# A change to a kernel

A Trainium2 kernel in raw Bass. Each change is traced through the code before it is run; then its result is given, and at the end why.

## The inputs

From the reference program:

~~~python
D_MODEL = 1024
BATCH = 1
SEQ = 512
DEPTH = 1
HEAD_DIM = 64
NSA_HEADS = 8
NSA_KV_GROUPS = 2
SWA_HEADS = 8
SWA_KV_GROUPS = 2
FOX_HEADS = 8
MIX_WIDTH = 8 * HEAD_DIM
N_BRANCH = 3
Q_BLOCK = 128
CMP_LEN = 32
CMP_STRIDE = 16
CMP_HIDDEN = 256
SLC_LEN = 64
SLC_TOPK = 8
NSA_WINDOW = 256
SWA_WINDOW = 128
N_BUCKETS = 32
MAX_DISTANCE = 128
D_FF = 256 * ((8 * D_MODEL // 3 + 255) // 256)
CONV_WIDTH = 3
RMS_EPS = 1e-6
NEG_INF = -1e30
FORCE_SCORE = 1e9
N_QK_GAINS = 6
KV_A = NSA_KV_GROUPS * HEAD_DIM
KV_B = SWA_KV_GROUPS * HEAD_DIM
IN_SPLITS = (
    ('a_q', NSA_HEADS * HEAD_DIM), ('a_kc', KV_A), ('a_vc', KV_A), ('a_ks', KV_A), ('a_vs', KV_A),
    ('a_kw', KV_A), ('a_vw', KV_A), ('a_gate', NSA_HEADS * 3),
    ('b_q', SWA_HEADS * HEAD_DIM), ('b_k', KV_B), ('b_v', KV_B),
    ('c_q', FOX_HEADS * HEAD_DIM), ('c_k', FOX_HEADS * HEAD_DIM), ('c_v', FOX_HEADS * HEAD_DIM),
    ('c_f', FOX_HEADS),
    ('merge', N_BRANCH * D_MODEL),
)
DEPTH_2 = 2
def setup_inputs(seed=0):
    out = dict(first_inputs(seed))
    for name, value in second_inputs(seed + 1).items():
        if name != "x":
            out[name + "_2"] = value
    return out
def setup_inputs(seed=0):
    import zlib
    import numpy as np
    out = dict(_drawn_inputs(seed))
    spreads = {}
    factors = {'qk_gain': 2.922,
     'sinks': 7.727,
     'conv_b': 3.78,
     'b_ada_2': 2.752,
     'q_scale_2': 8.0,
     'k_scale_2': 8.0,
     'sgu_ln_g_2': 25.069,
     'sgu_ln_b_2': 25.059,
     'b_spatial_2': 25.528,
     'w_branch_a_2': 3.224}
    for name, (base, spread) in spreads.items():
        noise = np.random.default_rng([zlib.crc32(name.encode()), seed]).standard_normal(out[name].shape)
        drawn = base * np.exp(spread * noise) if base else spread * noise
        out[name] = jnp.asarray(drawn.astype(out[name].dtype))
    for name, factor in factors.items():
        out[name] = (out[name] * factor).astype(out[name].dtype)
    return out
~~~

## The kernel

This version passes the check below. Parts that the changes do not touch are left out, as marked.

~~~python
from contextlib import ExitStack
import numpy as np
import concourse.bass as bass
from concourse import mybir
F32 = mybir.dt.float32
R32 = mybir.dt.float32r
ACT = mybir.ActivationFunctionType
ALU = mybir.AluOpType
AX = mybir.AxisListType
P = 128
T = 512
TT = T // P
D = 1024
DK = D // P
HD = 64
# ... lines 16 to 24 left out
LAYERS = 2
# ... lines 26 to 30 left out
SMALL = 4 * DK + 2
# ... lines 32 to 41 left out
    ident = np.eye(P, dtype=np.float32)
    block = ((p // HD) == (c // HD)).astype(np.float32)
# ... lines 44 to 75 left out
    before = (np.arange(P)[:, None] < np.arange(P)[None, :]).astype(np.float32)
    count = np.broadcast_to(np.arange((T // P + 1) * P, dtype=np.float32), (P, (T // P + 1) * P))
# ... lines 78 to 83 left out
    side = np.arange(P) // HD
    n_rows = 2 * MAX_NORMED
    norm = np.zeros((P, NORM_W), np.float32)
# ... lines 87 to 94 left out
        self.sem, self.n, self.eng = sem, 0, eng
# ... lines 96 to 99 left out
class Program:
    def __init__(self, nc, dram):
        self.nc, self.dram, self.previous, self.stages = nc, dram, None, 0
    def sb(self, ctx, name, shape, dtype=F32):
        return ctx.enter_context(self.nc.sbuf_tensor(f"{name}_{self.stages}", shape, dtype))
    def ps(self, ctx, name, shape):
        return ctx.enter_context(self.nc.psum_tensor(f"{name}_{self.stages}", shape, F32))
    def stage(self, *names, pool_dma=()):
        return Stage(self, names, pool_dma)
# ... lines 109 to 114 left out
        self.prog, self.names, self.pool_dma = prog, names + pool_dma, pool_dma
# ... lines 116 to 120 left out
        self.block = nc.Block()
        block = self.block.__enter__()
        before = self.prog.previous
        if before is not None and before.sems:
            @block.sync
            def _(sp):
                for name, sem in zip(before.names, before.sems):
                    if name not in before.pool_dma:
                        sp.sem_clear(sem)
        if before is not None and before.pool_dma:
            @block.gpsimd
            def _(pool):
                for name, sem in zip(before.names, before.sems):
                    if name in before.pool_dma:
                        pool.dma_reset(range(sem.num, sem.num + 1))
                        pool.sem_clear(sem)
# ... lines 137 to 147 left out
        self.loaded = [ctx.enter_context(prog.nc.semaphore(f"weights_loaded_{i}")) for i in range(slots)]
# ... lines 149 to 158 left out
    def slot(self, c, k, n, at=0):
        return self.mem[:, c % self.slots, at:at + k * n].rearrange("p (k n) -> p k n", k=k)
    def run_ahead(self, sp, end):
        for c in range(self.issued, min(end + self.slots, len(self.chunks))):
            if c >= self.slots:
                sp.wait_ge(self.used, c - self.slots + 1)
            for at, k, n, part, src in self.chunks[c]:
                sp.dma_start(self.slot(c, k, n, at)[part], src).then_inc(self.loaded[c % self.slots], 16)
        self.issued = max(self.issued, min(end + self.slots, len(self.chunks)))
# ... lines 168 to 172 left out
class Split:
    SEMS = ("hi_ready", "lo_ready", "piece_used")
    BUFFERS = 3
    def __init__(self, prog, ctx, ring, pieces):
        self.ring, self.pieces = ring, pieces
        self.hi = prog.sb(ctx, "pieces_hi", [P, self.BUFFERS, 4, P], R32)
        self.lo = prog.sb(ctx, "pieces_lo", [P, self.BUFFERS, 4, P], R32)
# ... lines 180 to 183 left out
        chunk, view, leaves = self.pieces[i]
# ... lines 185 to 189 left out
        chunk, view, leaves = self.pieces[i]
        dve.wait_ge(s["hi_ready"], i + 1)
        hi, lo = [self.like(view, x[:, i % self.BUFFERS, :, :]) for x in (self.hi, self.lo)]
# ... lines 193 to 204 left out
class Modulation:
    def __init__(self, prog, ctx, cond, first, end, buffers):
        self.buffers = buffers
        self.prog, self.cond, self.first, self.end = prog, cond, first, end
# ... lines 209 to 211 left out
        self.bank = prog.ps(ctx, "ada_sums", [P, 4 * (end - first)])
        self.loaded = [ctx.enter_context(prog.nc.semaphore(f"ada_loaded_{first}_{i}")) for i in range(self.buffers)]
        self.row = ctx.enter_context(prog.nc.semaphore(f"ada_row_{first}"))
        self.summed = ctx.enter_context(prog.nc.semaphore(f"ada_summed_{first}"))
# ... lines 216 to 251 left out
        cols = slice(4 * self.first, 4 * self.end)
        with prog.stage("biased") as (block, s):
            @block.tensor
            def _(pe):
                self.sum_columns(pe, self.all_rows)
            @block.vector
            def _(dve):
                dve.wait_ge(self.summed, self.end - self.first)
                dve.tensor_tensor(mod[:, cols], self.bank[:, :], small[:, cols], ALU.add).then_inc(s["biased"], 1)
                if self.end == ADA * LAYERS:
                    dve.wait_ge(s["biased"], 1)
                    for l in range(LAYERS):
                        for scale in (SCALE1, SCALE2):
                            part = mod[:, 6 * DK * l + scale:6 * DK * l + scale + DK]
                            dve.tensor_scalar(part, part, 1.0, None, ALU.add)
        with prog.stage("none") as (block, s):
            @block.sync
            def _(sp):
                for sem in self.loaded + [self.row, self.summed]:
                    sp.sem_clear(sem)
def split_pair(prog, ctx):
    return [prog.sb(ctx, name, [P, DK, T], R32) for name in ("h_hi", "h_lo")]
def split_tiles(prog, src, hi, lo):
    with prog.stage("hi_ready") as (block, s):
        @block.scalar
        def _(act):
            for k in range(src.shape[1]):
                act.copy(hi[:, k, :], src[:, k, :]).then_inc(s["hi_ready"], 1)
        @block.vector
        def _(dve):
            for k in range(src.shape[1]):
                dve.wait_ge(s["hi_ready"], k + 1)
                dve.tensor_tensor(lo[:, k, :], src[:, k, :], hi[:, k, :].bitcast(F32), ALU.subtract)
def rows(w, k=DK):
    return w.rearrange("(k p) n -> p k n", p=P)
def vectors(prog, ring, groups, also=()):
    nc = prog.nc
    with ExitStack() as ctx:
        lines = prog.sb(ctx, "lines", [P, len(groups), P])
        bank = prog.ps(ctx, "lines_turned", [P, len(groups), P])
        with prog.stage("loaded", "also_loaded", "turned") as (block, s):
            @block.sync
            def _(sp):
                for i, (dst, views) in enumerate(groups):
                    for at, count, cols, view in views:
                        sp.dma_start(lines[at:at + count, i, cols], view).then_inc(s["loaded"], 16)
                for dst, src in also:
                    sp.dma_start(dst, src).then_inc(s["also_loaded"], 16)
                if ring:
                    ring.run_ahead(sp, 0)
                if also:
                    sp.wait_ge(s["also_loaded"], 16 * len(also))
            @block.tensor
            def _(pe):
                pe.wait_ge(s["loaded"], 16 * sum(len(views) for dst, views in groups))
                for i, (dst, views) in enumerate(groups):
                    n = dst.shape[-1]
                    last = pe.transpose(bank[:, i, 0:n], lines[0:n, i, :], prog.ident[0:n, 0:n])
                last.then_inc(s["turned"], 1)
            @block.vector
            def _(dve):
                dve.wait_ge(s["turned"], 1)
                for i, (dst, views) in enumerate(groups):
                    dve.tensor_copy(dst, bank[:, i, 0:dst.shape[-1]])
def as_rows(view):
    return view.rearrange("(k p) -> k p", p=P)
ALL, LEFT, RIGHT = slice(0, P), slice(0, HD), slice(HD, P)
# ... lines 319 to 322 left out
        root = prog.sb(ctx, "root", [P, T])
        rstd = prog.sb(ctx, "rstd", [P, T])
# ... lines 325 to 327 left out
            def _(act):
                for k in range(DK):
                    if k >= 2:
                        act.wait_ge(s["summed"], k - 1)
                    act.activation(sq[:, k % 2, :], src[:, k, :], ACT.Square).then_inc(s["squared"], 1)
                act.wait_ge(s["summed"], DK)
                act.activation(root[:, :], total[:, :], ACT.Sqrt, bias=prog.eps[:, 0:1],
                               scale=1.0 / D).then_inc(s["root_ready"], 1)
            @block.tensor
            def _(pe):
                for k in range(DK):
                    pe.wait_ge(s["squared"], k + 1)
                    pe.matmul(total[:, :], prog.ones[:, :], sq[:, k % 2, :], start=(k == 0),
                              stop=(k == DK - 1)).then_inc(s["summed"], 1)
            @block.vector
            def _(dve):
                dve.wait_ge(s["root_ready"], 1)
                dve.reciprocal(rstd[:, :], root[:, :]).then_inc(s["rstd_ready"], 1)
                dve.wait_ge(s["rstd_ready"], 1)
                for k in range(DK):
                    dve.scalar_tensor_tensor(out=dst[:, k, :], in0=src[:, k, :], scalar=gain[:, k:k + 1],
                                             in1=rstd[:, :], op0=ALU.mult, op1=ALU.mult)
def transpose_tiles(prog, jobs, pieces=1):
# ... lines 351 to 358 left out
            def _(pe):
                for j, (sources, dst) in enumerate(jobs):
                    if j >= 4:
                        pe.wait_ge(s["emptied_dve"] if j % 2 == 0 else s["emptied_act"], (j - 4) // 2 + 1)
                    for i, src in enumerate(sources):
                        last = pe.transpose(banks[:, j % 4, i * P:(i + 1) * P], src, prog.ident[:, :])
                    last.then_inc(s["turned"], 1)
            @block.vector
            def _(dve):
                for j in range(0, len(jobs), 2):
                    dve.wait_ge(s["turned"], j + 1)
                    dve.tensor_copy(jobs[j][1], bank(j)).then_inc(s["emptied_dve"], 1)
            @block.scalar
            def _(act):
                for j in range(1, len(jobs), 2):
                    act.wait_ge(s["turned"], j + 1)
                    act.copy(jobs[j][1], bank(j)).then_inc(s["emptied_act"], 1)
# ... lines 376 to 380 left out
        last = 0
# ... lines 382 to 391 left out
def project_heads(prog, ring, tiles, h, end, normed, turned, tables=(), forget=None, sinks=None):
# ... lines 393 to 397 left out
        root = prog.sb(ctx, "root", [n_rows, T])
        rstd = prog.sb(ctx, "rstd", [n_rows, T])
        gather = prog.gather
# ... lines 401 to 411 left out
        made = [BiasTables(prog, ctx, line, dst, group, reach, i) for i, (dst, group, reach) in enumerate(tables)]
        side = prog.stage(*Split.SEMS, "emptied_dve", "emptied_act", "squared", "summed", "root_ready", "rstd_ready",
                          "spread_ready", "normed", "turned", "kept", *BiasTables.names(len(made)), *Forget.SEMS,
                          "sinks_loaded")
# ... lines 416 to 431 left out
                def _(pool):
                    forget.clear_rows(pool, s)
# ... lines 434 to 547 left out
        self.prog, self.tables, self.group, self.order = prog, tables, group, order
        self.width = tables.shape[2]
        self.first = 1 + (H + 2) * order
# ... lines 551 to 568 left out
        view = scratch[:, P - 1:P - 1 + P * (L_TAB - 1)].rearrange("h (p c) -> p h c", c=L_TAB - 1)
# ... lines 570 to 593 left out
class Forget:
    SEMS = ("bias_loaded", "logs_ready", "rows_clear", "rows_step")
    def __init__(self, prog, ctx, f, left, right):
        self.prog, self.f, self.left, self.right = prog, f, left, right
# ... lines 598 to 605 left out
    def logs(self, act, s, step):
# ... lines 607 to 617 left out
        elif step == 3:
            act.wait_ge(s["logs_ready"], 3)
            act.activation(work[:, 1, :], work[:, 1, :], ACT.Ln, bias=1.0).then_inc(s["logs_ready"], 1)
    def rows(self, dve, s, step):
        work, left, right, minus, prog = self.work, self.left, self.right, self.minus, self.prog
        if step == 0:
            dve.wait_ge(s["logs_ready"], 4)
            dve.wait_ge(s["rows_clear"], 2)
            dve.scalar_tensor_tensor(out=work[:, 2, :], in0=work[:, 0, :], scalar=0.0, in1=work[:, 1, :], op0=ALU.min,
                                     op1=ALU.subtract).then_inc(s["rows_step"], 1)
# ... lines 628 to 631 left out
        elif step == 2:
            dve.wait_ge(s["rows_step"], 2)
            dve.tensor_copy(left[HD:HD + H, :], left[0:H, :]).then_inc(s["rows_step"], 1)
        elif step in (3, 4):
# ... lines 636 to 638 left out
            dve.tensor_scalar(minus[hi, :], left[lo, :], -1.0, None, ALU.mult).then_inc(s["rows_step"], 1)
# ... lines 640 to 649 left out
def attention(prog, units, oT):
    nc = prog.nc
    with ExitStack() as ctx:
# ... lines 653 to 661 left out
        with prog.stage("scores_ready", "logits_ready", "probs_ready", "scaled", "turned_ready", "probsT_ready",
# ... lines 663 to 666 left out
            def _(pe):
# ... lines 668 to 686 left out
                def weigh(p):
                    x = units[2 * p]
                    m, cols = x["tile"]
# ... lines 690 to 710 left out
            def _(act):
                def exponentials(u):
# ... lines 713 to 718 left out
                    act.activation(prob[:, u % 6, 0:x["n"]], prob[:, u % 6, 0:x["n"]], ACT.Exp,
                                   bias=low[:, u % 8:u % 8 + 1], scale=-1.0,
# ... lines 721 to 735 left out
            def _(dve):
                link = Chain(s["dve_step"], dve)
                def logits(u):
# ... lines 739 to 743 left out
                    bias = prog.zeros[:, 0:x["n"]] if x["bias"] is None else x["bias"]
# ... lines 745 to 747 left out
                def scale(u):
# ... lines 749 to 774 left out
def unit(q, k, n, v, tile, opens, closes, bias=None, extra=None, sink=None, minus_sink=None, factor=None, first=True,
         last=True):
# ... lines 777 to 780 left out
def first_chunks(d):
# ... lines 782 to 787 left out
    def add(name, *parts):
        out.setdefault(name, len(chunks))
        at, listed = 0, []
        for view in parts:
            k, n = view.shape[1], view.shape[2]
            listed.append((at, k, n, ALL, view))
# ... lines 794 to 809 left out
                rows(wb[b], 4)[:, :, m * P:(m + 1) * P])
    for m in range(2):
        add("w_out", wo[:, :, m * 512:(m + 1) * 512])
    for part in range(2):
        for m in range(part * FH, (part + 1) * FH, 2):
            cols = slice(m * P, min(m + 2, (part + 1) * FH) * P)
            add(f"ffn_{part}", wg[:, :, cols], wu[:, :, cols])
# ... lines 817 to 822 stand in the diff
    with ExitStack() as ctx:
        ada_small = prog.sb(ctx, "ada_small", [P, 6 * DK * LAYERS + DK])
        pos = late[:, 0:32].rearrange("p (w l) -> p w l", w=2)
        cond = ada_small[:, 6 * DK * LAYERS:6 * DK * LAYERS + DK]
        ring = Ring(prog, ctx, chunks, 3, 32 * P)
        small = prog.sb(ctx, "small", [P, 6 + 2 * DK + 4 * FT])
        at_norm, at_taps = 6, 6 + 2 * DK
        gains = small[:, 0:6]
        norm_mix, norm_ffn = small[:, at_norm:at_norm + DK], small[:, at_norm + DK:at_taps]
        conv_w = small[:, at_taps:at_taps + 3 * FT].rearrange("p (i f) -> p i f", i=3)
        conv_b = small[:, at_taps + 3 * FT:at_taps + 4 * FT]
        with ExitStack() as mixers:
            oT = prog.sb(mixers, "oT", [P, 3, 4, T])
            h = split_pair(prog, mixers)
            heads = mixers.enter_context(ExitStack())
# ... lines 838 to 853 stand in the diff
                     (at_taps + 3 * FT, FT, ALL, as_rows(d["conv_b"][0]))]
                    + [(at_taps + i * FT, FT, ALL, as_rows(d["conv_w"][0, i])) for i in range(3)])
            second = (ada_small[:, :], [(6 * DK * l, 6 * DK, ALL, as_rows(d["b_ada_2"][l])) for l in range(LAYERS)]
                      + [(6 * DK * LAYERS, DK, ALL, as_rows(d["c_2"][0]))])
            third = (late[:, :],
                     [(16 * which, 16, ALL, d["cmp_pos"][0, which].rearrange("(l two) d -> l (two d)", two=2))
                      for which in range(2)]
                     + [(32 + l * SMALL + i * DK, DK, ALL, as_rows(d[name][l])) for l in range(LAYERS) for i, name in
# ... lines 862 to 885 stand in the diff
                mixer_b(prog, ring, at, h, oT, gains, tables_b)
            mixer_c(prog, ring, at, h, oT, gains)
            heads.close()
            with ExitStack() as merged:
                ada = Modulation(prog, merged, cond, 0, ADA_MERGE, 2)
                y = [prog.sb(merged, name, [P, DK, T], R32) for name in ("y_hi", "y_lo")]
                merge_branches(prog, ring, at["merge"], h, oT, y, 3, ada)
                residual_product(prog, ring, at["w_out"], y, xT, ada=ada)
                ada.finish(prog, mod, ada_small)
        with ExitStack() as ffn:
            h = split_pair(prog, ffn)
            with ExitStack() as whole:
                hT = prog.sb(whole, "hT_ffn", [P, DK, T])
                norm_model(prog, xT, norm_ffn, hT)
                split_tiles(prog, hT, *h)
            ada = Modulation(prog, ffn, cond, ADA_MERGE, ADA * LAYERS, 3)
            for part in range(2):
                conv_ffn(prog, ring, at, part, h, xT, conv_w, conv_b, ada)
            ada.finish(prog, mod, ada_small)
        with prog.stage("none") as (block, s):
            @block.sync
            def _(sp):
                ring.clear(sp)
WHOLE = slice(0, T)
def feature_tiles(ring, chunk, stride, start, dst):
    w = ring.slot(chunk, DK, stride)
    return [(chunk, w[:, :, start + i * P:start + (i + 1) * P], [(ALL, WHOLE, dst[:, i, :])])
            for i in range(dst.shape[1])]
def twin_tiles(ring, chunk, stride, start, dst, shifted=False):
# ... lines 915 to 923 left out
def mixer_a(prog, ring, at, h, oT, gains, pos, tables_b):
    nc, d = prog.nc, prog.dram
    with ExitStack() as ctx:
# ... lines 927 to 953 left out
        for m in range(H // 2):
            for t in range(TT):
                tile = (m, slice(t * P, (t + 1) * P))
                for branch in range(3):
                    for h in (2 * m, 2 * m + 1):
                        g, side = h // 4, half(h)
# ... lines 960 to 963 left out
                        if branch == 0:
                            n = (t + 1) * P
                            units.append(unit(query, kT[side, 0, g, 0:n], n,
                                              [(P, v_tok[:, j, g * HD:(g + 1) * HD]) for j in range(t + 1)], tile,
                                              bias=tables[:, h, T - n:T], factor=gate, **ends))
                        elif branch == 1:
                            j0 = max(0, t - 2)
                            n = (t + 1 - j0) * P
                            units.append(unit(query, kT[side, 1, g, j0 * P:j0 * P + n], n,
                                              [(P, w_tok[:, j, g * HD:(g + 1) * HD]) for j in range(j0, t + 1)], tile,
                                              bias=near[:, h, :] if t >= 2 else tables[:, h, T - n:T], factor=gate,
                                              **ends))
                        else:
                            n = 7 + 8 * t
                            first = 415 - P * t
                            units.append(unit(query, kcT[side, g, 0:n], n, [(n, vc[0:n, g, :])], tile,
                                              bias=tables[:, h, first:first + 16 * (n - 1) + 1:16],
                                              factor=factors[:, h:h + 1] if t == 0 else gate, **ends))
        attention(prog, units, oT[:, 0, :, :])
def compress(prog, ring, at, cT, kcT, vc, pos, gain, tables, near, w_tok, factors):
    nc, d = prog.nc, prog.dram
    with ExitStack() as ctx:
# ... lines 986 to 993 left out
        root = prog.sb(ctx, "root", [n_rows, 2 * N_CMP])
        rstd = prog.sb(ctx, "rstd", [n_rows, 2 * N_CMP])
        total = prog.ps(ctx, "total", [P, T])
        with prog.stage("loaded", "window_ready", "hidden_ready", "gelu_ready", "keys_made", "out_ready", "keys_ready",
                        "squared", "summed", "root_ready", "rstd_ready", "spread_ready") as (block, s):
            @block.sync
            def _(sp):
                for which in range(2):
                    sp.dma_start(w2[:, which, :, :], rows(d["cmp_w2"][0, which], 2)).then_inc(s["loaded"], 16)
                ring.run_ahead(sp, at["cmp_w1"] + 2)
            @block.tensor
            def _(pe):
                pe.wait_ge(s["loaded"], 32)
# ... lines 1007 to 1027 left out
                first = n_rows - 2
# ... lines 1029 to 1041 left out
            def _(dve):
# ... lines 1043 to 1059 left out
                dve.reciprocal(rstd[:, :], root[:, :]).then_inc(s["rstd_ready"], 1)
# ... lines 1061 to 1066 left out
            def _(act):
# ... lines 1068 to 1076 left out
                act.activation(root[:, :], total[0:n_rows, 0:2 * N_CMP], ACT.Sqrt, bias=prog.eps[0:n_rows, 0:1],
                               scale=1.0 / HD).then_inc(s["root_ready"], 1)
# ... lines 1079 to 1138 left out
def merge_branches(prog, ring, c0, h, oT, y, n_branch, ada=None):
# ... lines 1140 to 1147 left out
        whole = [oT[:, m // 4, m % 4, :] for m in range(DK)]
# ... lines 1149 to 1161 left out
            def _(sp):
                ring.run_ahead(sp, c0 + n)
# ... lines 1164 to 1254 left out
def residual_product(prog, ring, c0, y, xT, factor=None, ada=None):
# ... lines 1256 to 1265 left out
            def _(sp):
                ring.run_ahead(sp, c0 + 2)
            @block.tensor
            def _(pe):
                for m in range(DK):
                    if m >= 4:
                        pe.wait_ge(s["added"], m - 3)
                    for half in range(2):
                        split.product(pe, s, 2 * m + half, banks[:, m % 4, :], *y, 4 * half, half == 0, half == 1)
                    if ada:
                        ada.sum_columns(pe, ADA_B + ADA_C * (m - 1))
            @block.scalar
            def _(act):
                for i in range(2 * DK):
                    if ada and i % 2 == 0:
                        ada.load(act, ADA_B + ADA_C * (i // 2 - 1))
                    split.round(act, s, i)
# ... lines 1283 to 1322 left out
                def _(sp):
                    ring.run_ahead(sp, c0 + (FH + 1) // 2)
                @block.tensor
                def _(pe):
                    for m in range(FH):
                        for j, bank in enumerate((gate_ps, up_ps)):
                            if m >= 2:
                                pe.wait_ge(s["conv_ready"] if j == 0 else s["hid_ready"], m - 1)
                            for half in range(2):
                                split.product(pe, s, 4 * m + 2 * j + half, bank[:, m % 2, :], h_hi, h_lo, 4 * half,
                                              half == 0, half == 1)
                        ada.sum_columns(pe, ada_up + ADA_D * (m - 1))
# ... lines 1335 to 1413 left out
                def _(sp):
                    ring.run_ahead(sp, c1 + DK // 2)
                @block.tensor
                def _(pe):
                    for m in range(DK):
                        if m >= 4:
                            pe.wait_ge(s["added"], m - 3)
                        for j, k in enumerate(starts):
                            split.product(pe, s, n * m + j, banks[:, m % 4, :], hid_hi, hid_lo, k, j == 0, j == n - 1)
                        ada.sum_columns(pe, ada_down + ADA_D * (m - 1))
                @block.scalar
                def _(act):
                    for i in range(n * DK):
                        if i % n == 0:
                            ada.load(act, ada_down + ADA_D * (i // n - 1))
                        split.round(act, s, i)
# ... lines 1430 to 1445 left out
EXPERTS, TOP, GROUPS, TOP_GROUPS = 64, 8, 8, 4
# ... lines 1447 to 1459 left out
        at, listed = 0, []
        for view in parts:
# ... lines 1462 to 1479 left out
class Experts:
    WHOLE, FIRST, SECOND = range(3)
# ... lines 1482 to 1563 left out
        whole = prog.sb(ctx, "h_whole", [P, 2, T])
        vT = prog.sb(ctx, "vT_s", [P, T])
        sq = prog.sb(ctx, "squares", [P, 2, T])
        root = prog.sb(ctx, "root", [n_rows, T])
        rstd = prog.sb(ctx, "rstd", [n_rows, T])
        turned_sin = prog.sb(ctx, "rotated", [P, T])
        affine = prog.sb(ctx, "affine", [P, 2, SGU])
        stats = prog.sb(ctx, "stats", [P, TT, 6])
        moments = prog.sb(ctx, "moments", [P, TT, 4])
# ... lines 1573 to 1591 left out
        gains = [qk[:, 1:2]] + [qk[:, 0:1]] * 4
# ... lines 1593 to 1611 left out
            def _(pool):
                pool.memset(prog.zeros[:, :], 0.0)
# ... lines 1614 to 1825 left out
            def _(sp):
                sp.dma_start(w_s[:, :, :], d["w_spatial_2"][l].rearrange("g i j -> i g j")).then_inc(s["loaded"], 16)
                sp.dma_start(b_s[:, :], d["b_spatial_2"][l]).then_inc(s["loaded"], 16)
                sp.dma_start(pairs[:, :], d["cst_pairs"]).then_inc(s["loaded"], 16)
# ... lines 1830 to 1851 left out
            def _(act):
                for j in range(2):
                    act.wait_ge(s["turned"], j + 1)
                    act.copy(w_sT[:, 4 * j:4 * j + 4, :].rearrange("p g i -> p (g i)"), turned[:, j, :]).then_inc(s["w_ready"], 1)
# ... lines 1856 to 1872 left out
        hT = prog.sb(ctx, "hT_e", [P, DK, T])
# ... lines 1874 to 1877 left out
        stats = prog.sb(ctx, "stats", [P, TT, 2, 6])
        moments = prog.sb(ctx, "moments", [P, TT, 2])
        root = prog.sb(ctx, "root", [P, TT])
        rstd = prog.sb(ctx, "rstd", [P, TT, 2])
# ... lines 1882 to 1884 left out
        groups = prog.sb(ctx, "group_scores", [P, TT, 2 * GROUPS])
# ... lines 1886 to 1898 left out
        cols = prog.sb(ctx, "cols", [P, 20])
# ... lines 1900 to 1902 left out
        before, index = prog.before, prog.index
# ... lines 1904 to 1919 left out
            def _(pool):
                pool.memset(passes.x[:, :, :], 0.0).then_inc(s["cleared"], 1)
                last_token = pool.to_reg(T - 1)
                pool.wait_ge(s["cleared"], 1)
                pool.wait_ge(s["stored"], 16)
                for b in range(2):
                    pool.wait_ge(s["read_noted"], b + 1)
                    pool.sem_inc(s["go"], 1)
                    passes.gather(prog, pool, b, last_token).then_inc(passes.gathered[b], 16)
            @block.sync
            def _(sp):
                for j in range(2):
                    sp.dma_start(shared_up[:, j, :, :], rows(experts.shared[j])).then_inc(s["shared_loaded"], 16)
                sp.dma_start(shared_down[:, :, :], rows(experts.shared[2], 2)).then_inc(shared_down_loaded, 16)
                sp.wait_ge(s["h_copied"], 2 * TT)
                sp.dma_start(d["tokens"].rearrange("(t p) n -> p t n", p=P), h_tok[:, :, :]).then_inc(s["stored"], 16)
                sp.wait_ge(s["plan_ready"], 1)
                experts.first_loads(sp, plan)
                sp.wait_ge(s["stored"], 16)
# ... lines 1939 to 1945 left out
                def back(k):
                    if k >= 2:
                        pe.wait_ge(s["x_made"], k - 1)
                    for t in range(TT):
                        last = pe.transpose(banks[:, k % 2, t * P:(t + 1) * P], rows_hat[:, t, k * P:(k + 1) * P],
                                            prog.ident[:, :])
                    last.then_inc(s["back_made"], 1)
# ... lines 1953 to 2201 left out
def routed_experts(prog, experts, passes, seat, info, plan, base):
    nc, d = prog.nc, prog.dram
    with ExitStack() as ctx:
# ... lines 2205 to 2207 left out
        xT = prog.sb(ctx, "x_turned", [P, 2, DK, P])
# ... lines 2209 to 2217 left out
        with prog.stage("matched", "found", "noted", "read_noted", "turned", "copied_dve", "copied_act",
# ... lines 2219 to 2379 left out
            def _(act):
                def copy(r, b):
                    j = 2 * r + b
                    act.wait_ge(s["turned"], j + 1)
                    if past(r, 1):
                        all_waited(act, up_made[b], r)
                    act.copy(xT[:, b, 4:8, :].rearrange("p k n -> p (k n)"), turn_ps[:, 1, :]).then_inc(s["copied_act"], 1)
                def silu(r, b):
# ... lines 2388 to 2391 left out
                    act.activation(gated[:, b, :], up_ps[:, b, 0:FF], ACT.Silu).then_inc(s["silu_ready"], 1)
                def copy_hidden(r, b):
# ... lines 2394 to 2397 left out
                    act.copy(hidT[:, b, :], hid_ps[:, 0:FF]).then_inc(s["hid_copied"], 1)
                def weigh(r, b):
# ... lines 2400 to 2404 left out
                    act.activation(y[:, b, 512:1024], y_ps[:, 1, :], ACT.Copy,
                                   scale=share[:, bass.ds(j, 1)]).then_inc(s["y_act"], 1)
# ... lines 2407 to 2429 left out
            def _(dve):
# ... lines 2431 to 2444 left out
                def copy(r, b):
                    j = 2 * r + b
                    dve.wait_ge(s["turned"], j + 1)
                    if past(r, 1):
                        all_waited(dve, up_made[b], r)
                    dve.tensor_copy(xT[:, b, 0:4, :].rearrange("p k n -> p (k n)"),
                                    turn_ps[:, 0, :]).then_inc(s["copied_dve"], 1)
# ... lines 2452 to 2503 left out
def combine(prog, shared_down, hid, shared_loaded, xT, factor, gain, shift, rows_of_norm, out):
# ... lines 2505 to 2507 left out
    with ExitStack() as ctx:
        rows_sb = prog.sb(ctx, "rows_sb", [P, 2 * TT, half_r, D])
        rows_hat = prog.sb(ctx, "rows_hat", [P, 2, D])
        stats = prog.sb(ctx, "stats", [P, TT, 2, 6])
        moments = prog.sb(ctx, "moments", [P, TT, 2])
        root = prog.sb(ctx, "root", [P, TT])
        rstd = prog.sb(ctx, "rstd", [P, TT, 2])
# ... lines 2515 to 2518 left out
        with prog.stage(*[f"loaded_{j}" for j in range(2 * TT)], "halved", "paired", "turned", "updated", "rows_made",
# ... lines 2520 to 2546 left out
            def _(pe):
# ... lines 2548 to 2562 left out
                def forward(t):
                    if t >= 1:
                        pe.wait_ge(s["normalised"], 2 * t)
                    for m in range(DK):
                        pe.wait_ge(s["updated"], DK * t + m + 1)
                        last = pe.transpose(banks[:, 4 + m // 4, (m % 4) * P:(m % 4 + 1) * P], xT[:, m, tile(t)],
                                            prog.ident[:, :])
                        if m % 4 == 3:
                            last.then_inc(s["rows_made"], 1)
                def back(t):
                    if out is not None:
                        return
                    for m in range(DK):
# ... lines 2576 to 2579 left out
                        last = pe.transpose(banks[:, 6 + m // 4, (m % 4) * P:(m % 4 + 1) * P],
                                            rows_hat[:, t % 2, m * P:(m + 1) * P], prog.ident[:, :])
                        if m % 4 == 3:
                            last.then_inc(s["backed"], 1)
                pe.wait_ge(shared_loaded, 16)
                shared(0)
                shared(1)
                add(0, 0)
                add(0, 1)
                for t in range(1, TT):
# ... lines 2590 to 2598 stand in the diff
            def _(act):
                for t in range(TT):
                    act.wait_ge(s["moments_ready"], t + 1)
                    act.activation(root[:, t:t + 1], moments[:, t, 1:2], ACT.Sqrt,
                                   bias=prog.ln_eps[:, 0:1]).then_inc(s["root_ready"], 1)
                    act.wait_ge(s["offset_ready"], t + 1)
                    if out is not None and t >= 2:
                        act.wait_ge(s["finished"], t - 1)
                    for side in range(2):
                        act.activation(rows_hat[:, t % 2, side * 512:(side + 1) * 512], banks[:, 4 + side, :],
                                       ACT.Identity, bias=rstd[:, t, 1:2],
                                       scale=rstd[:, t, 0:1]).then_inc(s["normalised"], 1)
                    if out is None:
                        for m in range(DK if t < TT - 1 else 4):
                            if m % 4 == 0:
                                act.wait_ge(s["backed"], 2 * t + m // 4 + 1)
                            act.activation(xT[:, m, tile(t)], banks[:, 6 + m // 4, (m % 4) * P:(m % 4 + 1) * P],
                                           ACT.Identity, bias=shift[:, m:m + 1],
                                           scale=gain[:, m:m + 1]).then_inc(s["applied"], 1)
            def finish_rows(eng, t, scaled, finished, n):
                eng.wait_ge(s["normalised"], 2 * t + 2)
                eng.tensor_tensor(done_rows[:, t, :], rows_hat[:, t % 2, :], norm_rows[:, 0, :],
                                  ALU.mult).then_inc(s[scaled], 1)
                eng.wait_ge(s[scaled], n)
                eng.tensor_tensor(done_rows[:, t, :], done_rows[:, t, :], norm_rows[:, 1, :],
# ... lines 2624 to 2626 left out
                def _(pool):
                    pool.wait_ge(s["norm_loaded"], 32)
                    for t in range(TT - 1):
                        finish_rows(pool, t, "scaled", "finished", t + 1)
            @block.vector
            def _(dve):
# ... lines 2633 to 2639 left out
                def update(t):
                    for m in range(DK):
                        if m % 4 == 0:
                            dve.wait_ge(s["turned"], DK * (2 * t + 1) + m + 4)
                        dve.scalar_tensor_tensor(out=xT[:, m, tile(t)], in0=sums(t, m), scalar=factor[:, m:m + 1],
                                                 in1=xT[:, m, tile(t)], op0=ALU.mult, op1=ALU.add).then_inc(s["updated"], 1)
                def row_stats(t):
                    for side in range(2):
                        dve.wait_ge(s["rows_made"], 2 * t + side + 1)
                        dve.bn_stats(stats[:, t, side, :], banks[:, 4 + side, :]).then_inc(s["stats_ready"], 1)
                    dve.wait_ge(s["stats_ready"], 2 * t + 2)
                    dve.bn_aggr(moments[:, t, :],
                                stats[:, t, :, :].rearrange("p a n -> p (a n)")).then_inc(s["moments_ready"], 1)
                def row_scale(t):
                    dve.wait_ge(s["moments_ready"], t + 1)
                    dve.wait_ge(s["root_ready"], t + 1)
                    dve.reciprocal(rstd[:, t, 0:1], root[:, t:t + 1]).then_inc(s["rstd_ready"], 1)
                    dve.wait_ge(s["rstd_ready"], t + 1)
                    dve.scalar_tensor_tensor(out=rstd[:, t, 1:2], in0=moments[:, t, 0:1], scalar=-1.0,
                                             in1=rstd[:, t, 0:1], op0=ALU.mult, op1=ALU.mult).then_inc(s["offset_ready"], 1)
# ... lines 2660 to 2684 left out
        prog.before, prog.count, prog.index, prog.limits, prog.steps, prog.behind, prog.absent, prog.turns = [
            lists[:, sum(LISTS[0:i]):sum(LISTS[0:i + 1])] for i in range(len(LISTS))]
# ... lines 2687 to 2701 left out
                    prog.gather = prog.sb(heads, "gather", [P, SELECT_2])
                    prog.rope = prog.sb(heads, "rope", [P, 2 * T + P])
                    prog.zeros = prog.sb(heads, "zeros", [P, T])
# ... lines 2705 to 2717 left out
                    def _(sp):
                        ring.clear(sp)
# ... lines 2720 to 2735 left out
                    def _(sp):
                        experts.clear(sp)
                    @block.gpsimd
                    def _(pool):
                        passes.clear(pool)
# ... lines 2741 to 2746 left out
                    def _(sp):
                        sp.sem_clear(shared_loaded)
def build(nc, dram, out):
    prog = Program(nc, dram)
    dram["scratch"] = nc.dram_tensor("scratch", [H, P * L_TAB], F32, kind="Internal").ap()
    dram["tokens"] = nc.dram_tensor("tokens", [T, D], F32, kind="Internal").ap()
    dram["results"] = nc.dram_tensor("results", [T * TOP, D], F32, kind="Internal").ap()
    with ExitStack() as ctx:
        square = prog.sb(ctx, "square", [P, CST_W])
        prog.ones = prog.sb(ctx, "ones", [P, P])
        prog.eps = prog.sb(ctx, "eps", [P, 1])
        prog.ln_eps = prog.sb(ctx, "ln_eps", [P, 1])
        prog.ident = square[:, IDENT:IDENT + P]
        prog.block_ones = square[:, BLOCK:BLOCK + P]
        prog.window = square[:, WIN:WIN + P]
        prog.causal = square[:, CAUSAL:CAUSAL + T]
        prog.seen = square[:, SEEN:SEEN + 1]
        prog.fox = square[:, FOXSEL:FOXSEL + H]
        xT = prog.sb(ctx, "xT", [P, DK, T])
        with prog.stage("loaded") as (block, s):
            @block.sync
            def _(sp):
                sp.dma_start(square[:, :], dram["cst_square"]).then_inc(s["loaded"], 16)
                sp.wait_ge(s["loaded"], 16)
            @block.gpsimd
            def _(pool):
                pool.memset(prog.ones[:, :], 1.0)
                pool.memset(prog.eps[:, :], RMS_EPS)
                pool.memset(prog.ln_eps[:, :], LN_EPS)
        mod = prog.sb(ctx, "all_mod", [P, 6 * DK * LAYERS])
        late = prog.sb(ctx, "late", [P, 32 + LAYERS * SMALL])
# ... lines 2778 to 2789 left out
    arrays, dram = {}, {}
# ... lines 2791 to 2794 left out
        dram[name] = nc.dram_tensor(f"in_{name}_dram", a.shape, mybir.dt.from_np(a.dtype), kind="ExternalInput").ap()
# ... lines 2796 to 2798 left out
~~~

## The check

Each version is built for the chip and then run in the instruction-level simulator with its race detector on. The run must end, and the outputs must be finite and agree with the reference within bounds. A version can fail by a data race, a semaphore race, a deadlock, NaN or inf, wrong values, a read of memory that it has not written, or a refusal by the build. The simulator fills memory that was never written with NaN and refuses most reads of bytes that still belong to an earlier tile.

## Change 1, to the kernel above

~~~diff
--- before.py
+++ after.py
@@ -817,6 +817,127 @@
         for m in range(DK // 2):
             add(f"w_down_{part}", wd[:, part * FH:(part + 1) * FH, m * 256:(m + 1) * 256])
     return chunks, out
+def opening(prog, ring, x_tok, xT, h, groups, gains, norm, late, cond):
+    nc, d = prog.nc, prog.dram
+    hi, lo = h
+    with ExitStack() as ctx:
+        lines = prog.sb(ctx, "lines", [P, len(groups), P])
+        diag = prog.sb(ctx, "diagonals", [P, TT, P])
+        stats = prog.sb(ctx, "stats", [P, TT, 2, 6])
+        moments = prog.sb(ctx, "moments", [P, TT, 2])
+        mean_square = prog.sb(ctx, "mean_square", [P, TT])
+        root = prog.sb(ctx, "root", [P, TT + 1])
+        rstd = prog.sb(ctx, "rstd", [P, TT])
+        lines_ps = prog.ps(ctx, "lines_turned", [P, len(groups), P])
+        x_ps = prog.ps(ctx, "x_turned", [P, 3, T])
+        h_ps = prog.ps(ctx, "h_turned", [P, 4, T])
+        def load_lines(eng, s, i):
+            for at, count, cols, view in groups[i][1]:
+                eng.dma_start(lines[at:at + count, i, cols], view).then_inc(s[f"lines_{i}"], 16)
+        with prog.stage("x_0", "x_1", "x_2", "x_3", "gather_loaded", "lines_0", "lines_1", "lines_2", "lines_turned",
+                        "small_made", "ada_made", "late_made", "stats_made", "moments_made", "square_made", "root_made", "rstd_made",
+                        "diag_made", "x_made", "h_made", "x_copied_act", "x_copied_dve", "hi_made",
+                        "lo_made") as (block, s):
+            @block.sync
+            def _(sp):
+                for t in range(TT):
+                    sp.dma_start(x_tok[:, t, :], d["x"][0, t * P:(t + 1) * P, :]).then_inc(s[f"x_{t}"], 16)
+                ring.run_ahead(sp, 0)
+                load_lines(sp, s, 1)
+                load_lines(sp, s, 2)
+                sp.dma_start(prog.gather[:, :], d["cst_norm"]).then_inc(s["gather_loaded"], 16)
+                sp.wait_ge(s["gather_loaded"], 16)
+            @block.gpsimd
+            def _(pool):
+                pool.memset(prog.zeros[:, :], 0.0)
+            @block.tensor
+            def _(pe):
+                def turn_lines(i):
+                    pe.wait_ge(s[f"lines_{i}"], 16 * len(groups[i][1]))
+                    n = groups[i][0].shape[-1]
+                    pe.transpose(lines_ps[:, i, 0:n], lines[0:n, i, :], prog.ident[0:n, 0:n]).then_inc(s["lines_turned"], 1)
+                def turn_x(k):
+                    if k >= 3:
+                        j = k - 3
+                        pe.wait_ge(s["x_copied_dve"] if j % 2 else s["x_copied_act"], j // 2 + 1)
+                    for t in range(TT):
+                        if k == 0:
+                            pe.wait_ge(s[f"x_{t}"], 16)
+                        last = pe.transpose(x_ps[:, k % 3, t * P:(t + 1) * P], x_tok[:, t, k * P:(k + 1) * P], prog.ident[:, :])
+                    last.then_inc(s["x_made"], 1)
+                def scale_x(k):
+                    if k >= 4:
+                        pe.wait_ge(s["lo_made"], k - 3)
+                    for t in range(TT):
+                        if k == 0:
+                            pe.wait_ge(s["diag_made"], t + 1)
+                        last = pe.matmul(h_ps[:, k % 4, t * P:(t + 1) * P], x_tok[:, t, k * P:(k + 1) * P], diag[:, t, :],
+                                         start=True, stop=True)
+                    last.then_inc(s["h_made"], 1)
+                for k in range(3):
+                    turn_x(k)
+                turn_lines(0)
+                for k in range(DK):
+                    scale_x(k)
+                    if k + 3 < DK:
+                        turn_x(k + 3)
+                pe.wait_ge(s["small_made"], 1)
+                turn_lines(1)
+                turn_lines(2)
+            @block.scalar
+            def _(act):
+                load_lines(act, s, 0)
+                for t in range(TT):
+                    act.wait_ge(s["square_made"], t + 1)
+                    act.activation(root[:, t:t + 1], mean_square[:, t:t + 1], ACT.Sqrt,
+                                   bias=prog.eps[:, 0:1]).then_inc(s["root_made"], 1)
+                for k in range(DK):
+                    if k % 2 == 0:
+                        act.wait_ge(s["x_made"], k + 1)
+                        act.copy(xT[:, k, :], x_ps[:, k % 3, :]).then_inc(s["x_copied_act"], 1)
+                    if k == 0:
+                        act.wait_ge(s["small_made"], 1)
+                    act.wait_ge(s["h_made"], k + 1)
+                    act.activation(hi[:, k, :], h_ps[:, k % 4, :], ACT.Copy, scale=norm[:, k:k + 1]).then_inc(s["hi_made"], 1)
+                act.wait_ge(s["ada_made"], 1)
+                act.activation(cond, cond, ACT.Silu)
+            @block.vector
+            def _(dve):
+                for t in range(TT):
+                    dve.wait_ge(s[f"x_{t}"], 16)
+                    for side in range(2):
+                        dve.bn_stats(stats[:, t, side, :],
+                                     x_tok[:, t, side * 512:(side + 1) * 512]).then_inc(s["stats_made"], 1)
+                    dve.wait_ge(s["stats_made"], 2 * t + 2)
+                    dve.bn_aggr(moments[:, t, :], stats[:, t, :, :].rearrange("p a n -> p (a n)")).then_inc(s["moments_made"], 1)
+                    dve.wait_ge(s["moments_made"], t + 1)
+                    dve.scalar_tensor_tensor(out=mean_square[:, t:t + 1], in0=moments[:, t, 0:1], scalar=moments[:, t, 0:1],
+                                             in1=moments[:, t, 1:2], op0=ALU.mult, op1=ALU.add).then_inc(s["square_made"], 1)
+                for t in range(TT):
+                    dve.wait_ge(s["root_made"], t + 1)
+                    dve.reciprocal(rstd[:, t:t + 1], root[:, t:t + 1]).then_inc(s["rstd_made"], 1)
+                    dve.wait_ge(s["rstd_made"], t + 1)
+                    dve.tensor_scalar(diag[:, t, :], prog.ident, rstd[:, t:t + 1], None, ALU.mult).then_inc(s["diag_made"], 1)
+                def keep_lines(i, made):
+                    dve.wait_ge(s["lines_turned"], 1 if i == 0 else len(groups))
+                    dve.tensor_copy(groups[i][0], lines_ps[:, i, 0:groups[i][0].shape[-1]]).then_inc(s[made], 1)
+                keep_lines(0, "small_made")
+                dve.wait_ge(s["small_made"], 1)
+                for g in (0, 2, 4):
+                    dve.tensor_scalar(gains[:, g:g + 1], gains[:, g:g + 1], HD ** -0.5, None, ALU.mult)
+                for k in range(DK):
+                    if k % 2:
+                        dve.wait_ge(s["x_made"], k + 1)
+                        dve.tensor_copy(xT[:, k, :], x_ps[:, k % 3, :]).then_inc(s["x_copied_dve"], 1)
+                    dve.wait_ge(s["hi_made"], k + 1)
+                    dve.scalar_tensor_tensor(out=lo[:, k, :], in0=h_ps[:, k % 4, :], scalar=norm[:, k:k + 1],
+                                             in1=hi[:, k, :].bitcast(F32), op0=ALU.mult, op1=ALU.subtract).then_inc(s["lo_made"], 1)
+                keep_lines(1, "ada_made")
+                keep_lines(2, "late_made")
+                dve.wait_ge(s["late_made"], 1)
+                for l in range(LAYERS):
+                    q_scale = late[:, 32 + l * SMALL + 4 * DK:32 + l * SMALL + 4 * DK + 1]
+                    dve.tensor_scalar(q_scale, q_scale, HD ** -0.5, None, ALU.mult)
 def first_block(prog, xT, mod, late):
     nc, d = prog.nc, prog.dram
     chunks, at = first_chunks(d)
@@ -838,16 +959,6 @@
             prog.gather = prog.sb(heads, "gather", [P, NORM_W])
             prog.zeros = prog.sb(heads, "zeros", [P, T])
             x_tok = oT[:, 0:2, :, :].rearrange("p a b n -> p (a b n)").rearrange("p (t n) -> p t n", t=TT)
-            with prog.stage("loaded") as (block, s):
-                @block.sync
-                def _(sp):
-                    for t in range(TT):
-                        sp.dma_start(x_tok[:, t, :], d["x"][0, t * P:(t + 1) * P, :]).then_inc(s["loaded"], 16)
-                    sp.dma_start(prog.gather[:, :], d["cst_norm"]).then_inc(s["loaded"], 16)
-                    sp.wait_ge(s["loaded"], 16 * TT + 16)
-                @block.gpsimd
-                def _(pool):
-                    pool.memset(prog.zeros[:, :], 0.0)
             first = (small[:, 0:at_taps + 4 * FT],
                     [(0, 6, LEFT, d["qk_gain"][0]), (0, 6, RIGHT, d["qk_gain"][0]),
                      (at_norm, DK, ALL, as_rows(d["norm_mix"][0])), (at_norm + DK, DK, ALL, as_rows(d["norm_ffn"][0])),
@@ -862,24 +973,7 @@
                         enumerate(("ln1_g_2", "ln1_b_2", "ln2_g_2", "ln2_b_2"))]
                      + [(32 + l * SMALL + 4 * DK + i, 1, cols, d[name][l:l + 1, :]) for l in range(LAYERS)
                         for i, name in enumerate(("q_scale_2", "k_scale_2")) for cols in (LEFT, RIGHT)])
-            vectors(prog, ring, [first, second, third])
-            with prog.stage("none") as (block, s):
-                @block.vector
-                def _(dve):
-                    for g in (0, 2, 4):
-                        dve.tensor_scalar(gains[:, g:g + 1], gains[:, g:g + 1], HD ** -0.5, None, ALU.mult)
-                    for l in range(LAYERS):
-                        q_scale = late[:, 32 + l * SMALL + 4 * DK:32 + l * SMALL + 4 * DK + 1]
-                        dve.tensor_scalar(q_scale, q_scale, HD ** -0.5, None, ALU.mult)
-                @block.scalar
-                def _(act):
-                    act.activation(cond, cond, ACT.Silu)
-            transpose_tiles(prog, [([x_tok[:, t, m * P:(m + 1) * P] for t in range(TT)], xT[:, m, :])
-                                   for m in range(DK)])
-            with ExitStack() as whole:
-                hT = prog.sb(whole, "hT", [P, DK, T])
-                norm_model(prog, xT, norm_mix, hT)
-                split_tiles(prog, hT, *h)
+            opening(prog, ring, x_tok, xT, h, [first, second, third], gains, norm_mix, late, cond)
             with ExitStack() as biased:
                 tables_b = prog.sb(biased, "tables_b", [P, H, 256])
                 mixer_a(prog, ring, at, h, oT, gains, pos, tables_b)
@@ -2590,9 +2684,9 @@
                     add(t, 0)
                     forward(t - 1)
                     add(t, 1)
-                    back(t - 1)
                     if t + 1 < TT:
                         shared(t + 1)
+                    back(t - 1)
                 forward(TT - 1)
                 back(TT - 1)
             @block.scalar
~~~

### Trace

1. The diff, in order.
 - New `opening`: SBUF `lines`, `diagonals`, `stats`, `moments`, `mean_square`, `root`, `rstd`; PSUM `lines_ps` [P,3,128], `x_ps` [P,3,512], `h_ps` [P,4,512]; one stage with 24 semaphores.
 - Removed load stage: x, `cst_norm`, zeros memset.
 - Removed `vectors`, the "none" stage, `transpose_tiles`, `norm_model` and `split_tiles`; one `opening` call replaces them.
 - In `combine`, `back(t - 1)` moves behind `shared(t + 1)` on the tensor queue.

2. PSUM space. `lines_ps` takes 3*128*4 = 1536 bytes, one bank; `x_ps` takes 3 banks and `h_ps` 4: exactly 8. Would `x_ps` start at byte 1536 and cross banks? `ada_sums` ([P, 4*(end-first)]) is already allocated before `residual_product`'s full-bank `banks[:, m % 4, :]`, so tensors there must start on banks. No other PSUM tensor is printed as live at the call: `Modulation` is built later. It fits.

3. SBUF. `lines` was already 1536 bytes in `vectors`; `diag` is 2 KiB and the rest tens of bytes. The removed `hT` alone was 16 KiB, so the opening's peak falls.

4. Loads. Sync issues four x tiles, each on its own `x_t`, then ring chunks 0..2 (no `used` wait, since c < 3), then groups 1 and 2, then gather, and waits `gather_loaded` 16. ACT loads group 0. Does anything leave the stage in flight? PE waits `16 * len(groups[i][1])` on each `lines_i` and 16 on every `x_t`, so each count is the full total, and no partial count of several DMAs is used. `prog.gather` and `prog.zeros` are allocated before the call. The ring's loads have their own semaphores.

5. Statistics. DVE for t=0: waits `x_0`, two `bn_stats` over 512 columns (stats_made 2), waits 2, `bn_aggr`, waits 1, then mean*mean+var into column 0. At t=3 the waits are 8 and 4. ACT waits `square_made` t+1 and takes Sqrt with `prog.eps`, which is set by an earlier stage; no 1/D is wanted because the value is already a mean. DVE then waits `root_made`, makes the reciprocal, waits `rstd_made` before using it as pointer scalar, and writes `diag`. Every same-engine dependence has a semaphore, as the Trainium skill's Vector page demands: its DRAIN does not make a read-after-write safe.

6. Matmul meaning. `lhsT = x_tok[:, t, k-slice]` is [token, feature] and `diag` is [token, token], both F32 SBUF. The output is [feature, token] = x*rstd, 128 columns inside one bank. Four calls with `start=True` share one bank: does the later start harm the earlier columns? The Trainium skill's PSUM page says only bits are cleared, not data, and none of the columns accumulate further. Harmless.

7. Tensor order: turn_x(0), (1), (2), turn_lines(0), then scale_x(k), turn_x(k+3).
 - turn_x(3) wants `x_copied_act` 1. ACT's k=0 copy stands before its `small_made` and `h_made` waits and needs only `x_made` 1.
 - turn_x(4) wants `x_copied_dve` 1: DVE's copy 1 follows lo(0), which needs hi(0), which needs `h_made` 1 and `small_made`. scale_x(0) is already issued, and `small_made` comes from turn_lines(0), issued before it. No cycle.
 - turn_x(7): j=4, so `x_copied_act` 3, ACT's k=4 copy, behind hi(3), which needs h_made 4; scale_x(4) precedes turn_x(7).
 - scale_x(4) wants `lo_made` 1 and scale_x(7) wants 4: lo(3) needs x copy 3 (turn_x(3), issued long before) and hi(3).
 After DVE's diagonals, `keep_lines(0)` waits `lines_turned` 1, which needs no diagonal. ACT's roots come before its k loop and need only DVE's statistics. The queues advance to the end.

8. Bank sharing. Can PE write bank k%4 of `h_ps` while ACT reads it? ACT's read raises `hi_made`; DVE waits k+1 before its own read, then raises `lo_made`; PE waits that for k-4. So ACT's read is covered through DVE, and the two readers are themselves serial. In `x_ps` each tile has a single reader, ACT for even and DVE for odd, and the parity in `turn_x` picks the matching semaphore. In `lines_ps`, DVE reads column block 0 while PE would write 1 in the same bank; `pe.wait_ge(s["small_made"], 1)` prevents that, and `keep_lines(1)` waits 3, so both later transposes are done before DVE's read.

9. Small vectors. `norm` is written by `keep_lines(0)`; ACT waits `small_made` before reading it, and DVE waits it too. The `gains` scaling touches columns 0, 2 and 4 while ACT reads columns 6 on: disjoint. `cond` is in `ada_small`, written by `keep_lines(1)`; ACT waits `ada_made`. `q_scale` waits `late_made`. Group widths: 6+16+88 = 110 with FT = 22; 104; 100; all within 128.

10. hi and lo. `ACT.Copy` with a [P,1] `scale` is used already in `weigh`; it writes float32r, as `act.copy` did. `lo` = h*norm − hi has one PSUM tensor, one SBUF tensor and a pointer scalar, both SBUF operands starting at partition 0; waiting `hi_made` orders it. The result differs from the former norm only in rounding order.

11. `x_tok` aliases `oT`, 4*1024 floats; it is last read inside this stage, and `mixer_a` writes `oT` in a later one. `xT` is fully written, tiles 0,2,4,6 by ACT and 1,3,5,7 by DVE.

12. `combine`. `shared` is left out, so its own waits cannot be quoted. Did it lean on `back`'s waits? `forward(t-1)` already waits `updated` up to DK*t, which frees the sums of tile t-1, and `back` uses banks 6 and 7, apart from the sums. Must `back` precede `shared` for progress? ACT stalls at `backed` 2t-1 until PE reaches `back(t-1)`; `shared(t+1)` is built from the shared weights and `hid`, and no printed DVE wait ahead of that leads to `applied`. For t=3 the order is unchanged. `rows_hat` of t-1 stays intact, since ACT itself waits `backed` before moving on. No fault appears.

13. Weighing. No race, cycle, unwritten read or illegal operand follows from the printed lines. The riskiest new access is PE refilling `h_ps` behind two readers, closed by `pe.wait_ge(s["lo_made"], k - 3)` together with DVE's `hi_made` wait. The remaining doubt is the unseen body of `shared`. The forecast is a pass.

Verdict before the run: it passes the check (chance of passing: 87 in 100).

### Result

The version passed the check.

## Why change 1 passed

A near version failed with a data race:

~~~text
PsumBankConflict: PSUM bank conflict (core 0): DVE READ(lines_turned_1) and the earlier PE WRITE(lines_turned_1) both use PSUM bank 0, partitions 0-31, and nothing orders them: the earlier instruction is PE instruction #67 and engine DVE is only synchronized with PE instructions through #66.
Prior Instruction I-199 :  PE Matmult wait:S[lines_2_2]>=288 out=[dt.float32@lines_turned_1_set+256:[[384, 128], [1, 100]]] in=[dt.float32@square_0_set:[[905, 100], [1, 100]], dt.float32@lines_1_set+256:[[384, 100], [1, 128]]] start_tensor_calc=True stop_tensor_calc=True is_transpose=True tile_size=(128, 128) tile_position=(0, 0)  update:S[lines_turned_2]++1
[cut]
~~~

From that version to this one:

~~~diff
--- before.py
+++ after.py
@@ -882,4 +882,5 @@
                     if k + 3 < DK:
                         turn_x(k + 3)
+                pe.wait_ge(s["small_made"], 1)
                 turn_lines(1)
                 turn_lines(2)
@@ -919,5 +920,5 @@
                     dve.tensor_scalar(diag[:, t, :], prog.ident, rstd[:, t:t + 1], None, ALU.mult).then_inc(s["diag_made"], 1)
                 def keep_lines(i, made):
-                    dve.wait_ge(s["lines_turned"], i + 1)
+                    dve.wait_ge(s["lines_turned"], 1 if i == 0 else len(groups))
                     dve.tensor_copy(groups[i][0], lines_ps[:, i, 0:groups[i][0].shape[-1]]).then_inc(s[made], 1)
                 keep_lines(0, "small_made")
~~~

The place where it could most easily have broken is PSUM bank 0. All three line groups turn into `lines_ps` (1536 bytes), so PE may write one block while DVE copies another.

The near version's DVE waited `i + 1`. For group 1 that is 2, which the second line transpose meets, so nothing ordered the third. By the code, PE issues 12 + 1 + 32 + 20 = 65 transposes and matmuls before `turn_lines(1)`, making `turn_lines(1)` #66 and `turn_lines(2)` #67. The message matches: the writer is #67, waits 288 = 16 × 18, writes at offset 256, and DVE was synchronized only through #66. The message is cut before naming the reader; by the code it is `keep_lines(1)`, the only copy whose wait, for 2, leaves DVE at #66.

Now `1 if i == 0 else len(groups)` makes groups 1 and 2 wait 3, after every transpose. `pe.wait_ge(s["small_made"], 1)` puts PE's later transposes behind the read of block 0, but the printed code already orders that pair: `scale_x(4)` waits for `lo_made` 1, which follows `hi_made` 1, which ACT raises only after its own wait for `small_made`. The printed message does not show that second pair, and neither line was run alone.

The message and the Trainium skill's PSUM page agree on the rule: two engines on one bank and quadrant must be ordered, even at disjoint columns.

On a chip. No chip run of this version is shown, and a pass in the simulator leaves that open.

The trace in hindsight. The forecast was right. Step 8 decided it with the wait for 3. Its claim that PE's wait on `small_made` is what prevents a write beside the read of block 0 gives that line too much: the chain through `lo_made` orders the pair without it. Step 3 has a false aside, "the rest tens of bytes": `stats` alone is 4 × 2 × 6 × 4 = 192 bytes per partition, and the five small tensors total 276. The conclusion stands, since the removed `hT` held 16 KiB. Step 13 named the `h_ps` refill as riskiest, while the near version failed at `lines_ps`. Step 12 rests on the left-out body of `shared`; the pass settles that doubt for the simulator. The recounts of 24 semaphores, widths 110, 104 and 100, and the waits in steps 5 and 7 hold.

To carry over. When several transposes packed into one PSUM bank are copied out by another engine, check that each copy waits for every write already free to run into that bank, and that later writes wait for the copy; counting only the block's own transpose is not enough.
